# A change to a kernel

A Trainium2 kernel in raw Bass. Each change is traced through the code before it is run; then its result is given, and at the end why.

## The inputs

From the reference program:

~~~python
D_MODEL = 1024
BATCH = 1
SEQ = 512
DEPTH = 1
ATTN_HEADS = 8
ATTN_KV_HEADS = 2
ATTN_GROUP = ATTN_HEADS // ATTN_KV_HEADS
ATTN_HEAD_DIM = 64
ATTN_WIDTH = ATTN_HEADS * ATTN_HEAD_DIM
KV_WIDTH = ATTN_KV_HEADS * ATTN_HEAD_DIM
WINDOW = 128
ATTN_BLOCK = 128
HGRN_HEADS = 4
HGRN_DK = 128
HGRN_DV = 128
HGRN_WIDTH = HGRN_HEADS * HGRN_DK
HGRN_V_WIDTH = HGRN_HEADS * HGRN_DV
HGRN_CHUNK = 32
N_BRANCHES = 2
IN_WIDTH = ATTN_WIDTH + 2 * KV_WIDTH + 2 * HGRN_WIDTH + 2 * HGRN_V_WIDTH + N_BRANCHES * D_MODEL
PEER_HEADS = 8
PEER_N_KEYS = 128
PEER_N_EXPERTS = PEER_N_KEYS * PEER_N_KEYS
PEER_KEY_DIM = 128
PEER_TOPK = 16
PEER_TOKEN_BLOCK = 128
EPS = 1e-6
MASK_VALUE = -1e30
NSA_HEADS = 8
NSA_KV_GROUPS = 2
NSA_HPG = NSA_HEADS // NSA_KV_GROUPS
NSA_HEAD_DIM = 64
NSA_WIDTH = NSA_HEADS * NSA_HEAD_DIM
NSA_KV_WIDTH = NSA_KV_GROUPS * NSA_HEAD_DIM
CMP_BLOCK = 32
CMP_STRIDE = 16
CMP_HIDDEN = 128
SLC_BLOCK = 64
SLC_TOPK = 16
WINDOW_2 = 512
N_BRANCH = 3
MLA_HEADS = 8
def setup_inputs(seed=0):
    out = dict(first_inputs(seed))
    for name, value in second_inputs(seed + 1).items():
        if name != "x":
            out[name + "_2"] = value
    return out
def setup_inputs(seed=0):
    import zlib
    import numpy as np
    out = dict(_drawn_inputs(seed))
    spreads = {}
    factors = {'hgrn_lb_logits': 4.482,
     'hgrn_norm_g': 3.29,
     'norm_final_g': 2.875,
     'ada_b_2': 8.0,
     'norm_g_2': 8.0,
     'cmp_pos_2': 8.0,
     'cmp_k_w1_2': 6.258,
     'cmp_k_w2_2': 5.691,
     'q_norm_g_2': 8.0,
     'w_q_up_2': 2.933,
     'kv_norm_g_2': 8.0,
     'final_norm_g_2': 2.843}
    for name, (base, spread) in spreads.items():
        noise = np.random.default_rng([zlib.crc32(name.encode()), seed]).standard_normal(out[name].shape)
        drawn = base * np.exp(spread * noise) if base else spread * noise
        out[name] = __import__('jax').numpy.asarray(drawn.astype(out[name].dtype))
    for name, factor in factors.items():
        out[name] = (out[name] * factor).astype(out[name].dtype)
    return out
~~~

## The kernel

This version passes the check below. Parts that the changes do not touch are left out, as marked.

~~~python
from contextlib import ExitStack
import numpy as np
import concourse.bass as bass
from concourse import mybir
F32 = mybir.dt.float32
F32R = mybir.dt.float32r
BF16 = mybir.dt.bfloat16
I32 = mybir.dt.int32
U32 = mybir.dt.uint32
ALU = mybir.AluOpType
ACT = mybir.ActivationFunctionType
AX = mybir.AxisListType
P = 128
T = 512
NT = T // P
D = 1024
KD = D // P
HEADS = 8
# ... lines 19 to 21 left out
EXP_N = 128
TOPK = 16
# ... lines 24 to 53 left out
def program(nc, io):
    top = ExitStack()
    def sb(stack, name, shape, dt=F32):
        return stack.enter_context(nc.sbuf_tensor(name, shape, dt))
# ... lines 58 to 60 left out
        used.update(s.num for s in out)
# ... lines 62 to 72 left out
    ps = top.enter_context(nc.psum_tensor("ps", [P, 8, 512], F32))
# ... lines 74 to 81 left out
    def cst(name):
        a, w = CST[name]
        return cf[:, a:a + w]
# ... lines 85 to 98 left out
    class Turner:
        def __init__(self):
            self.loaded = [top.enter_context(nc.semaphore(f"tn_loaded{k}")) for k in range(3)]
            self.stored = [top.enter_context(nc.semaphore(f"tn_stored{k}")) for k in range(3)]
            self.turned = top.enter_context(nc.semaphore("tn_turned"))
# ... lines 104 to 109 left out
        def load(self, sp):
            j, n = self.n_load, len(self.src) * self.unit
            if j - self.first >= n:
                sp.wait_ge(self.turned, j - n + self.unit)
# ... lines 114 to 119 left out
        def after(self, sp):
            j = self.n_store
            k = (j - self.first) // self.unit % len(self.dst)
            sp.wait_ge(self.turned, j + self.unit)
            rows = u_rows[j * EXP_N:(j + self.unit) * EXP_N]
            for q in range(4):
                sp.dma_start(rows[:, q * 256:(q + 1) * 256].rearrange("(b l) d -> l b d", l=32),
                             self.dst[k][32 * q:32 * q + 32].rearrange("l j b k d -> l (j b) (k d)")).then_inc(self.stored[k], 16)
# ... lines 128 to 135 left out
        def turn(self, v):
# ... lines 137 to 144 left out
            nc.vector.transpose(self.dst[b][:, x], self.src[a][:, x].rearrange("p k (b l) -> p b k l", b=4)).then_inc(self.turned, 1)
# ... lines 146 to 157 left out
    class Weights:
# ... lines 159 to 167 left out
        def make_hi(self, act, i):
            act.wait_ge(self.loaded[i % RING], 16 * (i // RING + 1))
            nc.scalar.activation(self.hi[:, i % 2], self.raw[:, i % RING], ACT.Copy).then_inc(self.hi_ready, 1)
        def make_lo(self, pool, i):
            pool.wait_ge(self.hi_ready, i + 1)
            nc.gpsimd.tensor_tensor(self.lo[:, i % 2], self.raw[:, i % RING], self.hi[:, i % 2].bitcast(F32),
                                    ALU.subtract).then_inc(self.lo_ready, 1)
    def norm_stage(name, src, kt, mean, gain, shift=None, dst_hi=None, dst_lo=None, dst=None, ahead=None, store=None, keep=None):
        with ExitStack() as st:
# ... lines 177 to 186 left out
            if ahead is not None or store is not None:
                @block.sync
                def _(sp):
# ... lines 190 to 193 left out
                    if store is not None:
                        for k in range(kt):
                            sp.wait_ge(y_ready, k + 1)
                            sp.dma_start(store[:, k], dst[:, k]).then_inc(stored, 16)
                        sp.wait_ge(stored, 16 * kt)
            @block.scalar
            def _(act):
# ... lines 201 to 208 left out
                nc.scalar.activation(rstd[:], ps[:, 0], ACT.Sqrt, bias=cst("eps")).then_inc(root_ready, 1)
                if dst is None:
                    for k in range(kt):
                        act.wait_ge(y_ready, k + 1)
                        nc.scalar.activation(both(dst_hi[:, k]), normed(k), ACT.Copy).then_inc(hi_ready, 1)
# ... lines 214 to 219 left out
            def _(v):
                step = Chain(v, dve)
                def make_lo(k):
                    nc.vector.tensor_tensor(both(dst_lo[:, k]), normed(k), both(dst_hi[:, k]).bitcast(F32), ALU.subtract).then_inc(lo_dve, 1)
# ... lines 224 to 243 left out
            if dst is None:
                @block.gpsimd
                def _(pool):
# ... lines 247 to 249 left out
                    for k in range(0, kt, 2):
                        pool.wait_ge(hi_ready, k + 1)
                        nc.gpsimd.tensor_tensor(both(dst_lo[:, k]), normed(k), both(dst_hi[:, k]).bitcast(F32),
                                                ALU.subtract).then_inc(lo_pool, 1)
# ... lines 254 to 350 left out
    def attention_stage(name, jobs, units, chunks=NT, turns=0):
# ... lines 352 to 354 left out
        with ExitStack() as st:
# ... lines 356 to 360 left out
            scores_ready, negmax_ready, exp_ready, prob_ready, turned, copied, pv_done, unit_out, dve, sinkexp = sems(
# ... lines 362 to 374 left out
            def _(pe):
                def pv(g):
# ... lines 377 to 380 left out
                    pe.wait_ge(copied, last_job[g] + 1)
# ... lines 382 to 386 left out
                for i in range(n + 4):
# ... lines 388 to 399 left out
                    if i >= 3 and i - 3 < n:
# ... lines 401 to 403 left out
                        if j >= NPT:
                            pe.wait_ge(copied, j - NPT + 1)
# ... lines 406 to 408 left out
                        mm.then_inc(turned, 1)
# ... lines 410 to 450 left out
            def _(act):
                def copy(j):
                    job = jobs[j]
                    g = job["group"]
                    act.wait_ge(turned, j + 1)
# ... lines 456 to 459 left out
                    nc.scalar.activation(ptT[:, g % 2, c0:c0 + chunks, q * P:(q + 1) * P],
                                         ps[:, 3 + j % NPT, 0:chunks * P].rearrange("p (c q) -> p c q", c=chunks),
                                         ACT.Copy).then_inc(copied, 1)
                for j in range(n + 2):
                    if j < n:
                        job = jobs[j]
                        act.wait_ge(negmax_ready, j + 1)
                        if j >= NPB:
                            act.wait_ge(turned, j - NPB + 1)
# ... lines 469 to 505 left out
        for i, (name, dst) in enumerate(panels):
# ... lines 507 to 535 left out
    def running_sum(_, chain):
        src, dst = bA, bB
        for s in (1, 2, 4, 8, 16):
# ... lines 539 to 542 left out
            src, dst = dst, src
# ... lines 544 to 567 left out
    turned, last_turn = with_turns([("v", vt[:])] + [(f"hv {i}", hv[:, i]) for i in range(4)], hg[:, 2:4])
# ... lines 569 to 647 left out
    with ExitStack() as st:
        tok = sb(st, "kdec_tok", [P, HG, NT, P])
        NST = 8
# ... lines 651 to 653 left out
        S = dict(zip(names, sems(st, " ".join("hg_" + x for x in names))))
# ... lines 655 to 661 left out
        def _(act):
            for t in range(NT):
                act.wait_ge(S["turned"], t + 1)
                nc.scalar.activation(tok[:, :, t], ps[:, t % 2].rearrange("p (h d) -> p h d", h=HG), ACT.Copy).then_inc(S["tokc"], 1)
            for t in range(NT):
                act.wait_ge(S["o"], t + 1)
                nc.scalar.activation(hf[:, :, t * P:(t + 1) * P], ps[:, 6 + t % 2].rearrange("p (h s) -> p h s", h=HG),
                                     ACT.Copy).then_inc(S["oe"], 1)
        @block.vector
        def _(v):
# ... lines 672 to 674 left out
            for c in range(NC_):
                if c % 4 == 0:
# ... lines 677 to 680 left out
                    for h in range(HG):
                        ins = nc.vector.copy_predicated(at[:, t % 2, h], cst("hgrn_mask").bitcast(I32),
                                                        ps[:, 2 + t % 2, h * P:(h + 1) * P])
                    ins.then_inc(S["am"], 1)
                if c < NC_ - 1:
# ... lines 686 to 688 left out
                    if (c + 1) % 4 == 0 and c + 1 >= NST:
                        v.wait_ge(S["o"], (c + 1 - NST) // 4 + 1)
                    for h in range(HG):
# ... lines 692 to 694 left out
                        else:
                            ins = nc.vector.scalar_tensor_tensor(
                                out=state[:, (c + 1) % NST, h], in0=state[:, c % NST, h],
                                scalar=eb[:, h, c * CHUNK + CHUNK - 1:(c + 1) * CHUNK], in1=d, op0=ALU.mult, op1=ALU.add)
# ... lines 699 to 701 left out
        def _(pe):
            for t in range(NT):
# ... lines 704 to 707 left out
                mm.then_inc(S["turned"], 1)
# ... lines 709 to 723 left out
            def out(t):
# ... lines 725 to 728 left out
                for h in range(HG):
                    bank = ps[:, 6 + t % 2, h * P:(h + 1) * P]
                    nc.tensor.matmul(bank, hv[:, h, t], at[:, t % 2, h], start=True, stop=False, skip_group_check=True)
                    for c in range(4 * t, 4 * t + 4):
                        if c:
                            s = slice(CHUNK * (c % 4), CHUNK * (c % 4) + CHUNK)
                            mm = nc.tensor.matmul(bank[:, s], state[:, c % NST, h], hq[:, h, c * CHUNK:(c + 1) * CHUNK],
# ... lines 736 to 745 left out
    with ExitStack() as st:
# ... lines 747 to 750 left out
        S = dict(zip(names, sems(st, " ".join("hn_" + x for x in names))))
        block = st.enter_context(nc.Block())
        @block.scalar
        def _(act):
            nc.scalar.activation(sq[:], hf[:], ACT.Square).then_inc(S["sq"], 1)
            for h in range(HG):
# ... lines 757 to 759 left out
                nc.scalar.activation(rt[:, h % 2], ps[:, h], ACT.Sqrt, bias=cst("eps")).then_inc(S["root"], 1)
            for h in range(HG):
                act.wait_ge(S["y"], h + 1)
                nc.scalar.activation(y_hi[:, 4 + h], hg[:, h], ACT.Copy).then_inc(S["hi"], 1)
        @block.tensor
        def _(pe):
            pe.wait_ge(S["sq"], 1)
            for h in range(HG):
                nc.tensor.matmul(ps[:, h], cst("mean128"), sq[:, h], start=True, stop=True).then_inc(S["mean"], 1)
        @block.vector
        def _(v):
            step = Chain(v, S["dve"])
            for h in range(HG):
                v.wait_ge(S["root"], h + 1)
                step(nc.vector.reciprocal(rt[:, h % 2], rt[:, h % 2]))
                step(nc.vector.scalar_tensor_tensor(out=yt[:, h % 2], in0=hf[:, h], scalar=vec("hgrn_norm_g"),
                                                    in1=rt[:, h % 2], op0=ALU.mult, op1=ALU.mult))
                nc.vector.tensor_tensor(hg[:, h], hg[:, h], yt[:, h % 2], ALU.mult).then_inc(S["y"], 1)
            for h in range(HG):
                v.wait_ge(S["hi"], h + 1)
                nc.vector.tensor_tensor(y_lo[:, 4 + h], hg[:, h], y_hi[:, 4 + h].bitcast(F32), ALU.subtract).then_inc(S["lo"], 1)
# ... lines 781 to 783 left out
    with ExitStack() as st:
        ga = sb(st, "ga", [P, 2, T])
        gh = sb(st, "gh", [P, 2, T])
        part = sb(st, "part", [P, 2, T])
# ... lines 788 to 790 left out
        def merge_a(m):
            return lambda bank, chain: nc.vector.tensor_tensor(part[:, m % 2], bank, ga[:, m % 2], ALU.mult)
        def merge_h(m):
            def f(bank, chain):
                chain(nc.vector.tensor_tensor(gh[:, m % 2], bank, gh[:, m % 2], ALU.mult))
                chain(nc.vector.tensor_tensor(part[:, m % 2], part[:, m % 2], gh[:, m % 2], ALU.add))
                chain(nc.vector.tensor_copy(m_hi[:, m], part[:, m % 2]))
                return nc.vector.tensor_tensor(m_lo[:, m], part[:, m % 2], m_hi[:, m].bitcast(F32), ALU.subtract)
# ... lines 799 to 806 left out
        for m in range(KD):
            specs.append(dict(kind="T", src=(m_hi, m_lo, ALLK), on="dve", after=[31],
                              evac=lambda bank, chain, m=m: nc.vector.tensor_tensor(xT[:, m], bank, xT[:, m], ALU.add)))
# ... lines 810 to 823 left out
    HP = 2 * HEADS
    NPICK = HEADS * TOPK
    ND = 2
    TD = ND * P
    NG = NT - ND
    val = sb(pr, "val", [P, NT, HEADS, 2, TOPK])
    idx = sb(pr, "idx", [P, NT, HEADS, 2, TOPK], U32)
    rows_n2 = sb(pr, "rows_n2", [P, 2, KD, TD])
    expert = sb(pr, "expert", [P, NG, NPICK], U32)
    gate = sb(pr, "gate", [P, NT, HEADS, TOPK])
    i1T = sb(pr, "i1T", [P, TD])
    i2T = sb(pr, "i2T", [P, TD])
    gT = sb(pr, "gT", [P, TD])
    def top16(chain, n, src, values, where, rest):
        width = src(0).shape[-1]
        for half in range(2):
# ... lines 840 to 845 left out
            if half == 0:
                for r in range(n):
                    ins = nc.vector.match_replace(rest[:, r, 0:width], values(r)[:, s], src(r), -3.0e38)
                src = lambda r: rest[:, r, 0:width]
                chain(ins)
        return ins
    with ExitStack() as stq:
        NQ = 4
        q_ring = sb(stq, "q_ring", [P, NQ, T])
        keys = sb(stq, "keys", [P, HP, EXP_N])
        rest_q = sb(stq, "rest_q", [P, NT, EXP_N])
# ... lines 857 to 866 left out
        def rank(i):
            return lambda bank, chain: top16(chain, NT, lambda t: bank[:, t * P:(t + 1) * P],
                                             lambda t: val[:, t, i // 2, i % 2], lambda t: idx[:, t, i // 2, i % 2], rest_q)
# ... lines 870 to 874 left out
        norm_stage("n2", xT, KD, cst("mean1024"), lambda k: vec("norm_ffn_g", k), dst_hi=act_hi, dst_lo=act_lo, ahead=weights, keep=rows_n2)
# ... lines 876 to 880 left out
        for kind, i in order:
            if kind == "q":
                pre = [place["s", i - NQ]] if i >= NQ else []
                specs.append(use("T", "act", a_copy(q_ring[:, i % NQ]), pre=pre))
            else:
                specs.append(dict(kind="X", pe=scores(i), on="dve", evac=rank(i), after=[place["q", i]]))
        tsrc = sb(stq, "tsrc3", [P, 2, 2, KD, P])
        tdst = sb(stq, "tdst3", [P, 2, 2, 4, KD, 32])
        turner.begin([tsrc[:, k] for k in range(2)], [tdst[:, k] for k in range(2)], 2, T_PQ)
        panel_stage("pq", PAN["peerq"], with_side(specs, lambda u, s: 1 * (s["on"] == "dve")), weights=weights)
        with nc.Block() as block:
            @block.sync
            def _(sp):
                turner.drain(sp)
# ... lines 895 to 913 stand in the diff
            for n, w in names:
# ... lines 915 to 926 stand in the diff
            at += w
        w_rank = at - x0
        at = x0
        for n, w in (("stage", 2 * EXP_N * TS), ("rowm", 2 * TB * EXP_N), ("colm", 2 * TB * EXP_N)):
            size[n] = (at, w)
            at += w
        w_gates = at - x0
        at = x0
        for n, w in (("vd", RJ * D), ("gj", 2 * GB * TD), ("ulate", (NU - U_EARLY) * D), ("vlate", 4 * D)):
# ... lines 936 to 943 stand in the diff
            x = arena[:, a:a + w]
            return x if dt == F32 else x.bitcast(dt)
        hrows = cut("hrows").rearrange("p (t d) -> p t d", d=D)
        ud = cut("ud").rearrange("p (r k e) -> p r k e", r=RJ, e=P)
        junk = cut("junk", BF16).rearrange("p (x d) -> p x d", d=D)
        acc = cut("acc").rearrange("p (t d) -> p t d", d=D)
        park = cut("park").rearrange("p (r t) -> p r t", t=TD)
# ... lines 951 to 959 stand in the diff
        best = cut("best").rearrange("p (h k) -> p h k", h=HEADS)
        pos = cut("pos", U32).rearrange("p (h k) -> p h k", h=HEADS)
        posh = cut("posh", U32).rearrange("p (a h k) -> p a h k", a=2, h=HEADS)
        posx = cut("posx").rearrange("p (a n) -> p a n", a=4)
        posf = cut("posf").rearrange("p (a n) -> p a n", a=2)
        ptile = cut("ptile").rearrange("p (x a n) -> p x a n", x=2, a=2)
        turn_in = cut("turn_in").rearrange("p (a t n) -> p a t n", a=2, t=ND)
        stage = cut("stage").rearrange("p (b c t) -> p b c t", b=2, c=EXP_N)
        rowm = cut("rowm").rearrange("p (b x e) -> p b x e", b=2, x=TB)
        colm = cut("colm").rearrange("p (b x e) -> p b x e", b=2, x=TB)
        vd = cut("vd").rearrange("p (r d) -> p r d", r=RJ)
        gj = cut("gj").rearrange("p (r s c t) -> p r s c t", r=2, s=NST, c=GB)
        gates_m = gates.rearrange("c r t -> (c r t)")[0:NST * P * EXP_N * TS].rearrange("(s r c t) -> s r c t", s=NST, r=P, c=EXP_N)
        ada_w = cut("ada_w").rearrange("p (x i k e) -> p x i k e", x=2, i=4, k=KD)
        ada_row = cut("ada_row")[0:1].rearrange("p (x n) -> p x n", x=2)
        c_act = sb(st, "c_act", [P, KD])
        out_ab = cut("park")[:, 0:ND * D].rearrange("p (t d) -> p t d", d=D)
        gsum = sb(st, "gsum", [P, NT, HEADS])
# ... lines 978 to 984 stand in the diff
        stored = sems(st, "gx_stored0 gx_stored1")
        ada_loaded = sems(st, "gx_ada_loaded0 gx_ada_loaded1")
        u_landed = sems(st, " ".join(f"gx_u_landed{k}" for k in range(NU)))
        v_landed = sems(st, " ".join(f"gx_v_landed{k}" for k in range(NV)))
        ud_landed = sems(st, " ".join(f"gx_ud_landed{k}" for k in range(RJ)))
        vd_landed = sems(st, " ".join(f"gx_vd_landed{k}" for k in range(RJ)))
        gj_landed = sems(st, " ".join(f"gx_gj_landed{k}" for k in range(2)))
        block = st.enter_context(nc.Block())
        v_rows = io["v"].rearrange("c r d -> (c r) d")
        @block.sync
        def _(sp):
            def load_u(j):
                if j >= RJ:
                    sp.wait_ge(S["h"], j - RJ + 1)
                sp.dma_start(ud[:, j % RJ], io["u"][j]).then_inc(ud_landed[j % RJ], 16)
            for j in range(RJ):
                load_u(j)
            for g in range(6):
                if g >= 2:
# ... lines 1004 to 1012 stand in the diff
                sp.wait_ge(stored[b], 16 * NST // 2)
            for j in range(EXP_N):
                if j % GB == 0:
                    b = j // GB
                    if b >= 2:
                        sp.wait_ge(S["w"], (b - 1) * GB)
                    sp.dma_start(gj[:, b % 2], gates_m[:, :, j:j + GB].rearrange("s r c t -> r s (c t)")).then_inc(gj_landed[b % 2], 16)
                if j >= RJ:
                    sp.wait_ge(S["out"], j - RJ + 1)
                sp.dma_start(vd[:, j % RJ], io["v"][j]).then_inc(vd_landed[j % RJ], 16)
                if j + NPK < EXP_N:
                    load_u(j + NPK)
        @block.gpsimd
        def _(pool):
            def fetch(dst, table, n, landed):
                t, k = divmod(n, NPICK)
                nc.gpsimd.indirect_dma_start(
                    out=dst, out_offset=None, in_=table,
                    in_offset=bass.IndirectOffsetOnAxis(ap=expert[:, t, k:k + 1], axis=0)).then_inc(landed, 16)
            def fetch_u(n):
                if n % NPICK == 0:
                    pool.wait_ge(S["expert"], n // NPICK + 1)
                if n == U_EARLY:
                    for b in range(2):
                        pool.wait_ge(stored[b], 16 * NST // 2)
                if n >= NU:
                    pool.wait_ge(S["dot"], n - NU + 1)
                fetch(u_slot[n % NU], u_rows, n, u_landed[n % NU])
            def fetch_v(n):
                if n == 0:
                    pool.wait_ge(S["hrows"], NG)
                if n >= NV:
                    pool.wait_ge(S["pv"], n - NV + 1)
                fetch(v_slot[n % NV], v_rows, n, v_landed[n % NV])
            for n in range(U_EARLY):
                fetch_u(n)
                if n >= LAG:
                    fetch_v(n - LAG)
            for n in range(U_EARLY, NP_ + LAG):
                if n < NP_:
                    fetch_u(n)
                fetch_v(n - LAG)
        @block.vector
        def _(v):
# ... lines 1057 to 1063 stand in the diff
                                                  val[:, t, :, 0, a0:a1].unsqueeze(3).broadcast_to(shape),
                                                  val[:, t, :, 1, 0:nb].unsqueeze(2).broadcast_to(shape), ALU.add)
                step(ins)
                step(top16(step, HEADS, lambda h: cand[:, h], lambda h: best[:, h], lambda h: pos[:, h], rest))
                nc.vector.tensor_tensor(gate[:, t], best, best[:, :, 0:1].broadcast_to([P, HEADS, TOPK]),
                                        ALU.subtract).then_inc(S["shifted"], 1)
                nc.vector.tensor_scalar(posh[:, 0], pos, 4, None, ALU.logical_shift_right)
                nc.vector.tensor_copy(posx[:, 2], pos.rearrange("p h k -> p (h k)"))
                step(nc.vector.tensor_scalar(posh[:, 1], pos, 2, None, ALU.logical_shift_right))
                step(nc.vector.tensor_copy(posx[:, 0:2], posh.rearrange("p a h k -> p a (h k)")))
                step(nc.vector.tensor_scalar(posx[:, 1], posx[:, 1], 12.0, None, ALU.subtract))
                step(nc.vector.tensor_tensor(posf[:, 0], posx[:, 0], posx[:, 1], ALU.max))
                step(nc.vector.tensor_scalar(posx[:, 3], posf[:, 0], 4.0, 48.0, ALU.mult, ALU.add))
# ... lines 1077 to 1091 stand in the diff
                step(nc.vector.tensor_reduce(gsum[:, t], gate[:, t], AX.X, ALU.add))
# ... lines 1093 to 1102 stand in the diff
                    step(ins)
                    nc.vector.scalar_tensor_tensor(out=expert[:, t - ND], in0=ptile[:, x % 2, 1], scalar=float(EXP_N), in1=ptile[:, x % 2, 0],
                                                   op0=ALU.mult, op1=ALU.add).then_inc(S["expert"], 1)
            for x in range(NT):
                rank(x)
                if x:
                    finish(x - 1)
            finish(NT - 1)
            a, b = VEC["ada_b"][0], VEC["norm_g_2"][0]
            v.wait_ge(S["ada_columns"], 6)
            step(nc.vector.tensor_tensor(mod[:], ps[:, 7, 0:24], vecs[:, a:a + 24], ALU.add))
            step(nc.vector.tensor_scalar(gain2[:], mod[:, 8:16], 1.0, None, ALU.add))
            nc.vector.tensor_tensor(gain2[:], gain2[:], vecs[:, b:b + KD], ALU.mult)
            v.wait_ge(S["turned"], 1)
            for a, dst in enumerate((i1T, i2T, gT)):
                ins = nc.vector.tensor_copy(dst[:], ps[:, 4 + a, 0:TD])
            ins.then_inc(S["copied_t"], 1)
            v.wait_ge(S["copied_t"], 1)
            iota = cst("iota")
            for n in range(NSTEP):
                if n >= 2:
                    v.wait_ge(S["built"], n - 1)
                s = slice(n * TB, (n + 1) * TB)
                nc.vector.tensor_tensor(rowm[:, n % 2], iota.unsqueeze(1).broadcast_to([P, TB, EXP_N]),
                                        i1T[:, s].unsqueeze(2).broadcast_to([P, TB, EXP_N]), ALU.is_equal).then_inc(S["rowhot"], 1)
                for x in range(TB):
                    c = n * TB + x
                    ins = nc.vector.tensor_scalar(colm[:, n % 2, x], iota, i2T[:, c:c + 1], gT[:, c:c + 1], ALU.is_equal, ALU.mult)
                ins.then_inc(S["colhot"], 1)
            def weigh_panel(j):
                v.wait_ge(S["dgelu"], j + 1)
                b = j // GB
                v.wait_ge(gj_landed[b % 2], 16 * (b // 2 + 1))
                w = park[:, j % NPK].rearrange("p (s t) -> p s t", s=NST)
                nc.vector.tensor_tensor(w, w, gj[:, b % 2, :, j % GB], ALU.mult).then_inc(S["w"], 1)
            def dot(n):
                g, x = divmod(n, G)
                if n == 0:
                    v.wait_ge(S["hrows"], NG)
                if x == 0 and g >= 2:
                    v.wait_ge(S["gelu"], g - 1)
                v.wait_ge(u_landed[n % NU], 16 * (n // NU + 1))
                if n >= 2:
                    v.wait_ge(S["dot"], n - 1)
                nc.vector.tensor_tensor_reduce(out=junk[:, n % 2], in0=u_slot[n % NU], in1=hrows[:, n // NPICK], scale=1.0, scalar=0.0,
                                               op0=ALU.mult, op1=ALU.add, accum_out=dots[:, g % 2, x:x + 1]).then_inc(S["dot"], 1)
            def weigh(g):
                t, k = ND + g // PERT, G * (g % PERT)
# ... lines 1151 to 1155 left out
            def add_row(n):
                t, k = divmod(n, NPICK)
                g, x = divmod(n, G)
                v.wait_ge(S["weight"], g + 1)
                v.wait_ge(v_landed[n % NV], 16 * (n // NV + 1))
                row, by, out = v_slot[n % NV], wt[:, g % 3, x:x + 1], acc[:, t]
                if k == 0:
                    nc.vector.tensor_scalar(out, row, by, None, ALU.mult).then_inc(S["pv"], 1)
                else:
                    v.wait_ge(S["pv"], n)
                    nc.vector.scalar_tensor_tensor(out=out, in0=row, scalar=by, in1=out, op0=ALU.mult, op1=ALU.add).then_inc(S["pv"], 1)
            def add(x):
                t = (ND, 0, 1, ND + 1)[x]
                v.wait_ge(S["oturn"], x + 1)
                for c in range(2):
                    dst = xT[:, 4 * c:4 * c + 4, t * P:(t + 1) * P]
                    ins = nc.vector.tensor_tensor(dst, ps[:, 2 - 2 * (x % 2) + c].rearrange("p (m q) -> p m q", m=4), dst, ALU.add)
                ins.then_inc(S["oadd"], 1)
            weigh_panel(0)
            for g in range(EXP_N + 2):
                if g + 1 < EXP_N:
                    weigh_panel(g + 1)
                for x in range(G):
                    if g >= 2:
                        add_row(G * (g - 2) + x)
                    if g < EXP_N:
                        dot(G * g + x)
                if 1 <= g <= EXP_N:
                    weigh(g - 1)
                if g == PERT + 8:
                    add(0)
            for x in range(1, NT):
                add(x)
        @block.scalar
        def _(act):
            for t in range(NG):
                act.wait_ge(S["hturn"], t + 1)
                for c in range(2):
                    ins = nc.scalar.activation(hrows[:, t].rearrange("p (q k l) -> p k q l", q=4, l=32)[:, 4 * c:4 * c + 4],
                                               ps[:, 4 + 2 * t + c].rearrange("p (k q l) -> p k q l", k=4, l=32), ACT.Copy)
                ins.then_inc(S["hrows"], 1)
            def gate_exp(x):
                t = ORD[x]
                act.wait_ge(S["shifted"], x + 1)
                nc.scalar.activation(gate[:, t], gate[:, t], ACT.Exp).then_inc(S["expd"], 1)
            a = VEC["c"][0]
            nc.scalar.activation(c_act[:], vecs[:, a:a + KD], ACT.Silu).then_inc(S["c_act"], 1)
            for g in range(6):
                act.wait_ge(S["ada_rows"], g + 1)
                if g >= 2:
                    act.wait_ge(S["ada_columns"], g - 1)
                nc.scalar.activation(ada_row[:, g % 2], ps[0:1, 2 + g % 2], ACT.Copy).then_inc(S["ada_copied"], 1)
                if g in (2, 5):
                    gate_exp(0 if g == 2 else 1)
            def panel(j):
                act.wait_ge(S["h"], j + 1)
                if j == 0:
                    act.wait_ge(S["ada_columns"], 6)
# ... lines 1214 to 1220 stand in the diff
            for n in range(NSTEP):
                act.wait_ge(S["built"], n + 1)
# ... lines 1223 to 1230 stand in the diff
                    act.wait_ge(S["weight"], j - 1)
                nc.scalar.activation(ge[:, j % 2], dots[:, j % 2], ACT.Gelu).then_inc(S["gelu"], 1)
                if j + NPK < EXP_N:
                    panel(j + NPK)
            act.wait_ge(S["out"], EXP_N)
            for t in range(ND):
                for c in range(2):
                    ins = nc.scalar.activation(out_ab[:, t, c * T:(c + 1) * T], ps[:, 4 + 2 * t + c], ACT.Copy)
                ins.then_inc(S["osum"], 1)
        @block.tensor
        def _(pe):
            for t in range(NG):
                for m in range(KD):
# ... lines 1244 to 1256 stand in the diff
                if j == 0:
                    pe.wait_ge(S["copied_t"], 1)
                for t in range(ND):
                    for c in range(2):
                        mm = nc.tensor.matmul(ps[:, 4 + 2 * t + c], park[:, j % NPK, t * P:(t + 1) * P], vd[:, j % RJ, c * T:(c + 1) * T],
                                              start=j == 0, stop=j == EXP_N - 1)
                mm.then_inc(S["out"], 1)
            def turn(a, src):
                for t in range(ND):
                    mm = nc.tensor.transpose(ps[:, 4 + a, t * P:(t + 1) * P], src(t), ident)
                return mm
            def turn_out(x):
                t = (ND, 0, 1, ND + 1)[x]
                if x >= 2:
                    pe.wait_ge(S["oadd"], x - 1)
                if t < ND:
                    pe.wait_ge(S["osum"], t + 1)
                    if x == 1:
                        pe.wait_ge(S["dgelu"], EXP_N)
                else:
                    pe.wait_ge(S["pv"], (t - ND + 1) * NPICK)
                src = out_ab[:, t] if t < ND else acc[:, t - ND]
# ... lines 1279 to 1281 left out
            pe.wait_ge(S["hrows"], NG)
            pe.wait_ge(S["c_act"], 1)
            def columns(g):
                pe.wait_ge(S["ada_copied"], g + 1)
                for i in range(4):
                    mm = nc.tensor.matmul(ps[:, 7, 4 * g + i:4 * g + i + 1], ada_row[:, g % 2, i * P:(i + 1) * P], ident[0:1, 0:1],
                                          start=True, stop=True)
                mm.then_inc(S["ada_columns"], 1)
            for g in range(6):
                pe.wait_ge(ada_loaded[g % 2], 64 * (g // 2 + 1))
                if g >= 2:
                    pe.wait_ge(S["ada_copied"], g - 1)
                for k in range(KD):
                    mm = nc.tensor.matmul(ps[0:1, 2 + g % 2], c_act[:, k:k + 1], ada_w[:, g % 2, :, k], start=k == 0, stop=k == KD - 1)
                mm.then_inc(S["ada_rows"], 1)
# ... lines 1297 to 1303 stand in the diff
            turn(1, lambda t: turn_in[:, 1, t])
            pe.wait_ge(S["gates"], ND + 1)
            turn(2, lambda t: gate[:, t].rearrange("p h k -> p (h k)")).then_inc(S["turned"], 1)
            for n in range(NSTEP):
                pe.wait_ge(S["rowhot"], n + 1)
                pe.wait_ge(S["colhot"], n + 1)
                if n >= 2:
                    pe.wait_ge(S["copied"], n - 1)
# ... lines 1312 to 1317 stand in the diff
                if j + NPK < EXP_N:
                    hidden(j + NPK)
                if j == PERT + 6:
                    turn_out(0)
            for x in range(1, NT):
                turn_out(x)
    pr.close()
    recycle()
    if io["stop"] == "peer":
        return
    act_hi = sb(top, "act_hi2", [P, KD, T], F32R)
    act_lo = sb(top, "act_lo2", [P, KD, T], F32R)
    act_src = (act_hi, act_lo, ALLK)
    norm_stage("nf", xT, KD, cst("mean1024"), lambda k: vec("norm_final_g", k), dst=xT)
# ... lines 1332 to 1342 left out
    with ExitStack() as st:
# ... lines 1344 to 1368 left out
        def angles(inv):
            def f(_, chain):
                chain.eng.wait_ge(pos_loaded, 16)
                chain(nc.vector.tensor_copy(tmp[:, 0], posi[:]))
                for k in range(2):
                    ins = nc.vector.tensor_scalar(ang[:, k], tmp[:, 0], cst(inv), None, ALU.mult)
                chain(ins)
                for k in range(2):
                    ins = nc.vector.tensor_scalar(turn[:, k], ang[:, k], 1 / TWO_PI, 0.25 * k, ALU.mult, ALU.add)
                chain(ins)
                chain(nc.vector.tensor_scalar(turn[:], turn[:], MAGIC, MAGIC, ALU.add, ALU.subtract))
                for c in (C1, C2, C3):
                    chain(nc.vector.scalar_tensor_tensor(out=ang[:], in0=turn[:], scalar=-c, in1=ang[:], op0=ALU.mult, op1=ALU.add))
                chain(nc.vector.tensor_scalar(ang[:, 1], ang[:, 1], float(np.pi / 2), None, ALU.add))
# ... lines 1383 to 1386 left out
        def rotated(x, rows=slice(0, P), k=0, slot=0):
            def f(bank, chain):
                nc.vector.tensor_tensor(tmp[rows, slot], bank[rows], tabs[rows, k], ALU.mult)
                chain(nc.vector.tensor_tensor(x, x, tabs[rows, k + 1], ALU.mult))
                return nc.vector.tensor_tensor(x, x, tmp[rows, slot], ALU.add)
            return f
        def rope_use(name, x, of, slot):
            return emit("rope " + name, "dve", lambda bank: nc.tensor.matmul(bank, cst("rot64"), x, start=True, stop=True),
                        rotated(x, slot=slot), [of], "sin64", of)
        def blocks(a, src):
            def f(bank, chain):
                chain.eng.wait_ge(cmp_loaded, 48)
                for parity in range(2):
                    rows = slice(64 * parity, 64 * parity + 64)
                    for g in range(2):
                        of = (src if g == parity else bank)[rows].rearrange("p (n s two) -> p two s n", s=8, two=2)[:, parity]
                        for half in range(2):
                            pairs = slice(8 * half, 8 * half + 8)
                            ins = nc.vector.tensor_tensor(kb[rows, a, pairs, g], of[:, :, half:half + NCMP],
                                                          cpos[rows, pairs].unsqueeze(2).broadcast_to([64, 8, NCMP]), ALU.add)
                return ins
            return f
        def exchanged(src):
            return lambda bank: nc.tensor.matmul(bank, cst("exchange"), src[:], start=True, stop=True)
# ... lines 1411 to 1416 left out
        def hidden(bank, chain):
            for a in range(2):
                ins = nc.scalar.activation(hid[:, a, :, 0:NCMP], bank[:, a * 64:a * 64 + 2 * NCMP].rearrange("p (g n) -> p g n", g=2), ACT.Silu)
            return ins
# ... lines 1421 to 1429 left out
        def rope_cmp(bank, chain):
# ... lines 1431 to 1433 left out
            return nc.vector.tensor_tensor(kcr[:, 0:NCMP], kcr[:, 0:NCMP], ktmp[:, 0:NCMP], ALU.add)
# ... lines 1435 to 1443 left out
        def cmp_less_max(q, g):
            def f(bank, chain):
                s4 = bank[:, 0:128].rearrange("p (h k) -> p h k", h=4)
                top = stat[:, q, 0, 4 * g:4 * g + 4]
                chain(nc.vector.tensor_reduce(top, s4, AX.X, ALU.max))
                return nc.vector.tensor_tensor(sc[:, q, 4 * g:4 * g + 4], s4, top.unsqueeze(2).broadcast_to([P, 4, 32]), ALU.subtract)
            return f
        def cmp_normed(_, chain):
            flat_stat = lambda i: stat[:, :, i]
            chain(nc.vector.tensor_reduce(flat_stat(1), sc[:], AX.X, ALU.add))
            chain(nc.vector.reciprocal(flat_stat(2), flat_stat(1)))
            gates = glt[:, :, 0:24].rearrange("p q (h b) -> p q h b", b=3)[:, :, :, 0]
            nc.vector.tensor_tensor(flat_stat(3), flat_stat(2), gates, ALU.mult)
            mask = cst("cmp_mask").rearrange("p (q k) -> p q k", q=NT).unsqueeze(2).broadcast_to([P, NT, 8, 32])
            chain(nc.vector.tensor_tensor(sc[:], sc[:], mask, ALU.mult))
            return nc.vector.tensor_tensor(sc[:], sc[:], stat[:, :, 3].unsqueeze(3).broadcast_to([P, NT, 8, 32]), ALU.mult)
# ... lines 1460 to 1465 left out
        def latent_mean(sq, mean):
            def f(bank):
                for k, x in enumerate(sq):
                    mm = nc.tensor.matmul(bank, cst(mean), x, start=k == 0, stop=k == len(sq) - 1)
# ... lines 1470 to 1478 left out
        def root_of(dst):
            return lambda bank, c: nc.scalar.activation(dst, bank, ACT.Sqrt, bias=cst("eps"))
# ... lines 1481 to 1489 left out
        specs += [emit("hidden", "act", first_layer, hidden, ["kb", "vb"], "clear")]
# ... lines 1491 to 1493 left out
        specs += [emit("cmp keys", "dve", cmp_keys, lambda bank, c: nc.vector.tensor_copy(kcr[:], bank[:, 0:32]), ["hidden"]),
                  emit("cmp values", "dve", cmp_values, lambda bank, c: nc.vector.tensor_copy(vcr[:].rearrange("p g d -> p (g d)"), bank[:, 0:128]),
                       ["hidden"])]
        specs += [use("T", "dve", v_copy(kr2[:]), name="kr"), rope_use("ks", ks2[:], "ks", 0),
                  emit("rope cmp", "dve", lambda bank: nc.tensor.matmul(bank[:, 0:32], cst("rot64"), kcr[:], start=True, stop=True),
# ... lines 1499 to 1507 left out
        specs += [emit("rope kr", "dve", lambda bank: nc.tensor.matmul(bank[rope_kr], cst("rot32")[rope_kr], kr2[rope_kr], start=True, stop=True),
# ... lines 1509 to 1521 left out
        specs += [emit(f"cmp turned {g}", "act", cmp_turn(g), lambda bank, c, g=g: nc.scalar.activation(pcT[:, g], bank, ACT.Copy), ["cmp normed"])
# ... lines 1523 to 1525 left out
        norm_stage("n3", xT, KD, cst("mean1024"), lambda k: gain2[:, k:k + 1], shift=lambda k: mod[:, k:k + 1],
# ... lines 1527 to 1534 left out
    with ExitStack() as st:
# ... lines 1536 to 1539 left out
        with nc.Block() as block:
# ... lines 1541 to 1549 left out
            def _(pe):
                pe.wait_ge(ld, 32)
                def rotate(h):
# ... lines 1553 to 1555 left out
                    nc.tensor.matmul(ps[64:96, 6 + h % 2], cst("rot32")[64:96], qm[64:96, h], start=True, stop=True).then_inc(rt, 1)
# ... lines 1557 to 1573 left out
            def _(act):
                for h in range(HEADS):
                    act.wait_ge(qp, h + 1)
                    nc.scalar.activation(qm[0:96, h], ps[0:96, h % 2], ACT.Copy).then_inc(qe, 1)
                    act.wait_ge(kp, h + 1)
                    nc.scalar.activation(km[0:64, h], ps[0:64, 2 + h % 2], ACT.Copy).then_inc(ke, 1)
                for t in range(NT):
                    act.wait_ge(vp, t + 1)
                    nc.scalar.activation(vm[:, t], ps[:, 4 + t % 2], ACT.Copy).then_inc(ve, 1)
            @block.vector
            def _(v):
                step = Chain(v, dve)
                r = slice(64, 96)
                for h in range(HEADS):
# ... lines 1588 to 1590 left out
                    nc.vector.tensor_tensor(qm[r, h], qm[r, h], tmp[r, h % 2], ALU.add).then_inc(ap, 1)
# ... lines 1592 to 1697 left out
def lay_out(a):
# ... lines 1699 to 1703 left out
    part = [w[:, o[i]:o[i + 1]] for i in range(9)]
# ... lines 1705 to 1713 left out
    part = [w[:, o[i]:o[i + 1]] for i in range(13)]
# ... lines 1715 to 1749 left out
def build(nc, shapes, stop=""):
    io = {"stop": stop}
    for name, (shape, dt) in shapes.items():
        io[name] = nc.dram_tensor("in_" + name, shape, dt, kind="ExternalInput").ap()
    io["out"] = nc.dram_tensor("out_0", [P, KD, T], F32, kind="ExternalOutput").ap()
    io["gates"] = nc.dram_tensor("gates", [EXP_N, P, T], F32, kind="Internal").ap()
# ... lines 1756 to 1764 left out
~~~

## The check

Each version is built for the chip and then run in the instruction-level simulator with its race detector on. The run must end, and the outputs must be finite and agree with the reference within bounds. A version can fail by a data race, a semaphore race, a deadlock, NaN or inf, wrong values, a read of memory that it has not written, or a refusal by the build. The simulator fills memory that was never written with NaN and refuses most reads of bytes that still belong to an earlier tile. The race detector takes semaphore waits and drains, with what follows from them, as order. Queue order serves between TensorE's matmuls and transposes, except in the row-tile case below; on another engine it does not order a compute instruction's write after an earlier compute instruction's read, whatever the distance. It also counts as data races, when nothing orders them, two engines on one PSUM bank and 32-partition quadrant, reads included; two matmuls from different row tiles of one tiling mode into one bank and quadrant; and two Pool instructions in which different Q7 cores both read or both write the same 16 partitions, the cores being counted from each operand's start partition. A wait on an engine's compute instruction covers its earlier compute instructions. Most reads of SBUF or PSUM bytes last written under another tensor's name are refused, padding included.

## Change 1, to the kernel above

~~~diff
--- before.py
+++ after.py
@@ -895,19 +895,21 @@
     acts.close()
     gates = io["gates"]
     with ExitStack() as st:
-        NU, NV = 6, 10
-        U_EARLY, V_EARLY = 4, 2
+        NU, U_EARLY = 8, 6
         LAG = 2
         G = 2
         NP_ = NG * NPICK
         PERT = NPICK // G
         RJ = 3
         GB = 4
-        NPK = 47
+        NPK_A, NPK_B = 16, 16
+        NPK = NPK_A + NPK_B
         TB, TS = 4, 32
         NSTEP, PER, NST = TD // TB, TS // TB, TD // TS
+        BETWEEN, PART = NSTEP // NPK_B, 2
         ORD = list(range(ND, ND + 1)) + list(range(ND)) + list(range(ND + 1, NT))
         NCAND = 4 * TOPK + 4 * (TOPK - 4)
+        STRIDE = 8.0 * EXP_N
         size = {}
         def layout(names):
             at = 0
@@ -915,12 +917,12 @@
                 size[n] = (at, w)
                 at += w
             return at
-        W_FIX = layout([("hrows", NG * D), ("ud", RJ * D), ("junk", D), ("acc", NG * D), ("urow", U_EARLY * D),
-                        ("park", NPK * TD), ("turn_in", 2 * ND * NPICK)])
+        W_FIX = layout([("hrows", NG * D), ("ud", RJ * D), ("urow", U_EARLY * D),
+                        ("vrow", 2 * D), ("junk", D), ("acc", NG * D), ("park", NPK * TD), ("turn_in", 2 * ND * NPICK)])
         top_of = {}
         x0 = W_FIX
         at = x0
-        for n, w in (("onehot", 2 * 2 * HEADS * TOPK * TOPK), ("idf", 2 * HEADS * 2 * TOPK), ("rest", HEADS * NCAND), ("cand", HEADS * NCAND),
+        for n, w in (("far", 2 * 2 * HEADS * TOPK * TOPK), ("idf", 2 * HEADS * 2 * TOPK), ("rest", HEADS * NCAND), ("cand", HEADS * NCAND),
                      ("best", HEADS * TOPK), ("pos", HEADS * TOPK), ("posh", 2 * HEADS * TOPK), ("posx", 4 * HEADS * TOPK),
                      ("posf", 2 * HEADS * TOPK), ("ptile", 2 * 2 * NPICK)):
             size[n] = (at, w)
@@ -936,8 +938,8 @@
             size[n] = (at, w)
             at += w
         w_late = at - x0
-        size["ada_w"] = (size["park"][0], 8 * D)
-        size["ada_row"] = (size["park"][0] + 8 * D, 2 * T)
+        size["ada_w"] = (size["junk"][0], 8 * D)
+        size["ada_row"] = (size["junk"][0] + 8 * D, 2 * T)
         arena = sb(st, "arena", [P, x0 + max(w_rank, w_gates, w_late)])
         def cut(name, dt=F32):
             a, w = size[name]
@@ -951,9 +953,10 @@
         u_slot = [cut("urow")[:, k * D:(k + 1) * D] for k in range(U_EARLY)]
         u_slot += [cut("ulate")[:, k * D:(k + 1) * D] for k in range(NU - U_EARLY)]
         v_slot = [rows_n2[:, 1, 4 * k:4 * k + 4].rearrange("p k t -> p (k t)") for k in range(2)]
+        v_slot += [cut("vrow")[:, k * D:(k + 1) * D] for k in range(2)]
         v_slot += [cut("vlate")[:, k * D:(k + 1) * D] for k in range(4)]
         NV = len(v_slot)
-        onehot = cut("onehot").rearrange("p (x a h k j) -> p x a h k j", x=2, a=2, h=HEADS, k=TOPK)
+        far = cut("far").rearrange("p (x a h k j) -> p x a h k j", x=2, a=2, h=HEADS, k=TOPK)
         idf = cut("idf").rearrange("p (x h a k) -> p x h a k", x=2, h=HEADS, a=2)
         rest = cut("rest").rearrange("p (h c) -> p h c", h=HEADS)
         cand = cut("cand").rearrange("p (h c) -> p h c", h=HEADS)
@@ -978,7 +981,7 @@
         dots = sb(st, "dots", [P, 2, G])
         ge = sb(st, "ge", [P, 2, G])
         wt = sb(st, "wt", [P, 3, G])
-        names = ("eq shifted expd gates expert picked turned copied_t dve rowhot colhot built copied "
+        names = ("shifted expd gates expert picked turned copied_t dve rowhot colhot built copied "
                  "hturn hrows dot gelu weight pv h dgelu w out osum oturn oadd "
                  "c_act ada_rows ada_copied ada_columns")
         S = dict(zip(names.split(), sems(st, " ".join("gx_" + x for x in names.split()))))
@@ -1004,9 +1007,11 @@
                     sp.wait_ge(S["ada_rows"], g - 1)
                 for i in range(4):
                     sp.dma_start(ada_w[:, g % 2, i], io["panels"][PAN["ada"] + 4 * g + i]).then_inc(ada_loaded[g % 2], 16)
-            for j in range(RJ, NPK):
+            for j in range(RJ, NPK_A + RJ):
                 load_u(j)
             for s in range(NST):
+                for j in range(NPK_A + RJ + s * NPK_B // NST, min(NPK, NPK_A + RJ + (s + 1) * NPK_B // NST)):
+                    load_u(j)
                 sp.wait_ge(S["copied"], (s + 1) * PER)
                 sp.dma_start(gates_m[s], stage[:, s % 2]).then_inc(stored[s % 2], 16)
             for b in range(2):
@@ -1057,7 +1062,10 @@
             step = Chain(v, S["dve"])
             def rank(x):
                 t = ORD[x]
-                nc.vector.tensor_copy(idf[:, x % 2], idx[:, t])
+                step(nc.vector.tensor_copy(idf[:, x % 2], idx[:, t]))
+                nc.vector.scalar_tensor_tensor(out=idf[:, x % 2].rearrange("p h a k -> p (h a) k"),
+                                               in0=cst("iota16").unsqueeze(1).broadcast_to([P, 2 * HEADS, TOPK]), scalar=STRIDE,
+                                               in1=idf[:, x % 2].rearrange("p h a k -> p (h a) k"), op0=ALU.mult, op1=ALU.add)
                 for a0, a1, nb, at in ((0, 4, TOPK, 0), (4, TOPK, 4, 4 * TOPK)):
                     shape = [P, HEADS, a1 - a0, nb]
                     ins = nc.vector.tensor_tensor(cand[:, :, at:at + (a1 - a0) * nb].rearrange("p h (a b) -> p h a b", b=nb),
@@ -1077,15 +1085,12 @@
                 step(nc.vector.scalar_tensor_tensor(out=posx[:, 3], in0=posf[:, 0], scalar=16.0, in1=posx[:, 3],
                                                     op0=ALU.mult, op1=ALU.min))
                 step(nc.vector.tensor_tensor(posf[:, 1], posx[:, 2], posx[:, 3], ALU.subtract))
+                step(nc.vector.tensor_scalar(posf[:], posf[:], STRIDE, None, ALU.mult))
                 for a in range(2):
-                    ins = nc.vector.tensor_tensor(onehot[:, x % 2, a].rearrange("p h k j -> p (h k) j"),
-                                                  posf[:, a].unsqueeze(2).broadcast_to([P, HEADS * TOPK, TOPK]),
-                                                  cst("iota16").unsqueeze(1).broadcast_to([P, HEADS * TOPK, TOPK]), ALU.is_equal)
+                    ins = nc.vector.tensor_tensor(far[:, x % 2, a], idf[:, x % 2, :, a].unsqueeze(2).broadcast_to([P, HEADS, TOPK, TOPK]),
+                                                  posf[:, a].rearrange("p (h k) -> p h k", h=HEADS).unsqueeze(3).broadcast_to(
+                                                      [P, HEADS, TOPK, TOPK]), ALU.subtract)
                 step(ins)
-                for a in range(2):
-                    ins = nc.vector.tensor_tensor(onehot[:, x % 2, a], onehot[:, x % 2, a],
-                                                  idf[:, x % 2, :, a].unsqueeze(2).broadcast_to([P, HEADS, TOPK, TOPK]), ALU.mult)
-                ins.then_inc(S["eq"], 1)
             def finish(x):
                 t = ORD[x]
                 v.wait_ge(S["expd"], x + 1)
@@ -1093,10 +1098,10 @@
                 step(nc.vector.reciprocal(gsum[:, t], gsum[:, t]))
                 nc.vector.tensor_tensor(gate[:, t], gate[:, t], gsum[:, t].unsqueeze(2).broadcast_to([P, HEADS, TOPK]),
                                         ALU.mult).then_inc(S["gates"], 1)
-                v.wait_ge(S["eq"], x + 1)
                 for a in range(2):
                     dst = turn_in[:, a, t] if t < ND else ptile[:, x % 2, a]
-                    ins = nc.vector.tensor_reduce(dst, onehot[:, x % 2, a].rearrange("p h k j -> p (h k) j"), AX.X, ALU.add)
+                    ins = nc.vector.tensor_reduce(dst, far[:, x % 2, a].rearrange("p h k j -> p (h k) j"), AX.X, ALU.min,
+                                                  apply_absolute_value=True)
                 if t < ND:
                     ins.then_inc(S["picked"], 1)
                 else:
@@ -1214,7 +1219,7 @@
                 if j >= NPK:
                     act.wait_ge(S["out"], j - NPK + 1)
                 nc.scalar.activation(park[:, j % NPK], ps[:, j % 2, 0:TD], ACT.Gelu).then_inc(S["dgelu"], 1)
-            for j in range(NPK):
+            for j in range(NPK_A):
                 panel(j)
                 if j in (5, 13):
                     gate_exp(2 if j == 5 else 3)
@@ -1223,8 +1228,11 @@
                 s = n // PER
                 if n % PER == 0 and s >= 2:
                     act.wait_ge(stored[s % 2], 16 * (s // 2))
-                nc.scalar.activation(stage[:, s % 2, :, n % PER * TB:(n % PER + 1) * TB].rearrange("p c t -> p t c"),
-                                     ps[:, 2 + n % 2].rearrange("p (t c) -> p t c", t=TB), ACT.Copy).then_inc(S["copied"], 1)
+                nc.scalar.activation(stage[:, s % 2, :, n % PER * TB:(n % PER + 1) * TB],
+                                     ps[:, 2 + n % 2].rearrange("p (t c) -> p c t", t=TB), ACT.Copy).then_inc(S["copied"], 1)
+                if n % BETWEEN == 0 and n:
+                    panel(NPK_A + n // BETWEEN - 1)
+            panel(NPK - 1)
             for j in range(EXP_N):
                 act.wait_ge(S["dot"], G * (j + 1))
                 if j >= 2:
@@ -1244,13 +1252,15 @@
                     mm = nc.tensor.transpose(ps[:, 4 + 2 * t + m // 4, (m % 4) * P:(m % 4 + 1) * P],
                                              rows_n2[:, 1, m, t * P:(t + 1) * P], ident)
                 mm.then_inc(S["hturn"], 1)
-            def hidden(j):
-                pe.wait_ge(ud_landed[j % RJ], 16 * (j // RJ + 1))
-                if j >= 2:
-                    pe.wait_ge(S["dgelu"], j - 1)
-                for k in range(KD):
+            def hidden(j, part=range(KD)):
+                if part[0] == 0:
+                    pe.wait_ge(ud_landed[j % RJ], 16 * (j // RJ + 1))
+                    if j >= 2:
+                        pe.wait_ge(S["dgelu"], j - 1)
+                for k in part:
                     mm = nc.tensor.matmul(ps[:, j % 2, 0:TD], ud[:, j % RJ, k], rows_n2[:, 0, k], start=k == 0, stop=k == KD - 1)
-                mm.then_inc(S["h"], 1)
+                if part[-1] == KD - 1:
+                    mm.then_inc(S["h"], 1)
             def outputs(j):
                 pe.wait_ge(S["w"], j + 1)
                 pe.wait_ge(vd_landed[j % RJ], 16 * (j // RJ + 1))
@@ -1297,7 +1307,7 @@
                 if g:
                     columns(g - 1)
             columns(5)
-            for j in range(NPK):
+            for j in range(NPK_A):
                 hidden(j)
             pe.wait_ge(S["picked"], ND)
             turn(0, lambda t: turn_in[:, 0, t])
@@ -1312,6 +1322,9 @@
                 for x in range(TB):
                     mm = nc.tensor.matmul(ps[:, 2 + n % 2, x * P:(x + 1) * P], rowm[:, n % 2, x], colm[:, n % 2, x], start=True, stop=True)
                 mm.then_inc(S["built"], 1)
+                if n % PART == PART - 1:
+                    k = KD // (BETWEEN // PART) * (n % BETWEEN // PART)
+                    hidden(NPK_A + n // BETWEEN, range(k, k + KD // (BETWEEN // PART)))
             pe.wait_ge(S["copied"], NSTEP)
             for j in range(EXP_N):
                 outputs(j)
~~~

### Trace

1. Hunks in order.
 - Constants: NU 6→8, U_EARLY 4→6, V_EARLY gone, NPK 47→16+16, BETWEEN = 64//16 = 4, PART = 2, STRIDE = 1024.
 - Arena layout: `urow` is 6·D, new `vrow` 2·D, `junk` and `acc` come after it, and `onehot` becomes `far`.
 - `ada_w`/`ada_row` now start at `junk`.
 - Two `vrow` slots join `v_slot`.
 - Semaphore `eq` is removed.
 - The sync queue loads u panels between gate stores.
 - `rank`/`finish` pick by distance and absolute minimum instead of by one-hot sum.
 - ACT runs 16 panels first and 16 among the gate copies; the stage copy is iterated `p c t`.
 - `hidden` takes a part; PE runs halves of it in banks 0/1 between gate matmuls in banks 2/3.

2. Space. Fixed part in words: old 12·1024 + 47·256 + 512 = 24832; new 16·1024 + 32·256 + 512 = 25088. `w_rank` is 12288, `w_gates` 10240 and `w_late` 3072+2048+2048+4096 = 11264 on both sides, so the arena grows by 256 words, 1 KiB. The widths of `cf` and `vecs` are left out, so the total cannot be formed. Semaphores change by +2 (u), +2 (v, from 6 real slots to 8), −1 (`eq`).

3. Does the ada overlay collide? It spans `junk` (1024), `acc` (2048) and park words 0..5119; `ada_row` takes park words 5120..6143, so slots 0..23. The end, 9216, is below 11264 where `turn_in` begins, so `finish` writes elsewhere. `panel(0)` waits `ada_columns` 6, hence after all reads of `ada_w` and `ada_row`. DVE writes `junk` in `dot` and `acc` in `add_row`, both after `v.wait_ge(S["ada_columns"], 6)`. `urow` and `vrow` lie below `junk`, so early gathers do not touch it. All cuts share the name `arena`. Closed.

4. Gather slots. Early u gathers n = 0..5 use the six `urow` slots. Early `fetch_v(n - LAG)` covers 0..3, slots `rows_n2[:, 1]` and `vrow`; `fetch_v(0)` waits `hrows` NG, so the PE transposes that read `rows_n2[:, 1]` are done. `fetch_u(6)`, the first `ulate` slot, waits both `stored` at 64, and `fetch_v(4)` follows in the same stream. `stored` implies `copied` 64 and `built` 64, so stage, rowm and colm are free.
 Can Pool and DVE lock? At Pool step n, `fetch_u(n)` waits dot ≥ n−7 and `fetch_v(n-2)` waits pv ≥ n−9. `dot(n-8)` is preceded by `add_row(n-12)`, whose row was fetched at step n−10. `add_row(n-10)` precedes `dot(n-6)` and needs only rows fetched earlier. Progress holds.

5. Picking, values. `idf` becomes 1024·j + idx_j with idx in 0..127. `posf` holds positions 0..15, scaled by 1024. `far[h,k,j]` = 1024·(j−sel) + idx_j. At j = sel it is idx; elsewhere its magnitude is at least 1024−127 = 897. The minimum of absolute values is therefore idx. The largest value is 15·1024+127 = 15487, exact in fp32. Index 0 gives 0. Selection is right if the absolute value precedes the minimum, which is what `apply_absolute_value=True` says; whether the builder accepts it with `ALU.min` is on no printed line, and the Trainium skill does not say.

6. Picking, shapes. `idf[:, x % 2]` is [P,8,2,16], contiguous, so `(h a)` merges to 16, matching iota16 broadcast to [P,16,16]. `far` is [P,8,16,16]; in0 has h step 32, k step 0, j step 1; in1 has h 16, k 1, j 0. Three free dimensions each. All of it is SBUF over all partitions.

7. Picking, order on DVE. Copy to `idf` is stepped, as the in-place scalar_tensor_tensor needs. That instruction is itself unstepped; is `far` reading it raw? The `step(ins)` on the candidates follows, and a wait on an engine's compute instruction covers its earlier compute instructions. `posf[:, 1]` is stepped, the scaling is stepped, and both `far` writes end in `step(ins)`. So removing `v.wait_ge(S["eq"], x + 1)` loses nothing. Reuse: rank(x) writes `far[x%2]` after many steps that follow finish(x−2)'s reduces, and `posf` after rank(x−1)'s stepped reads. `idf[x%2]` was last read by rank(x−2)'s stepped subtraction. The body of `Chain` is left out; its use everywhere is increment then wait. Closed.

8. PE parts. With PART 2, n=1 gives k = 4·0, `hidden(16, 0..3)`; n=3 gives k = 4, `hidden(16, 4..7)` and the `h` increment to 17. n=33 and 35 do panel 24; n=61 and 63 do panel 31, bringing h to 32. `start` falls only at k=0 and `stop` at k=7. The open group sits in bank 0 or 1, while the interposed starts hit banks 2/3. By the Trainium skill's PSUM page a first_mm clears bits only in its own bank and quadrants, so the sum survives. The wait for `ud` and `dgelu` is at the part containing k=0; the second half needs no more.

9. ACT pairing. At n=4 `panel(16)` waits h 17, met after PE n=3. At n=60 `panel(30)` waits h 31, from n=59; then `panel(31)`. PE `hidden(18)` at n=9 waits dgelu 17, which ACT gives after copy 4. `hidden(31)` at n=61 waits dgelu 30, panel 29 at n=56. Bank j%2 is thus read before being rewritten. Gate banks keep `copied` ≥ n−1. `gate_exp(2)` and `(3)` at j = 5 and 13 stay inside the first 16 panels, before PE waits `picked`. Closed without a cycle.

10. Sync queue. First run loads u 3..18; `load_u(18)` waits h 16, met by the first 16 panels. s=0 loads 19, 20, the latter waiting h 18 (PE n=7), then the store waits copied 8. s=3 loads 25, 26: h 24 at n=31, store at copied 32. s=6 loads 31 alone: h 29 at n=51; s=7 is range(33, 32), empty.
 Does PE starve? `hidden(19)` at n=13 needs load 19, waiting h 17 only. `hidden(21)` at n=21 needs load 21, issued after store 0. `hidden(31)` at n=61 follows store 5, copied 48. ACT at n=16 waits stored[0] 16, after copied 8; at n=56 it waits stored[1] 48, stores 1, 3, 5. Then `load_u(32)` at j=0 continues the sequence, so no panel is skipped or doubled. Each `ud` slot has one load in flight, since its reload waits h of the panel that used it.

11. Main loop with 32 slots. `panel(j+32)` waits out j+1, and PE issues `outputs(j)` before `hidden(j+32)`; `hidden(j+32)` waits dgelu j+31, given by ACT at loop j−1. `turn_out(0)` at j=70 waits pv 128, reached at g=65, before DVE needs `oturn` at g=72. `out_ab` covers slots 0..7, written after out 128.

12. Stage copy. Both sides are [P,128,4]; element (c,t) comes from t·128+c as before, so gate values are unchanged.

13. Weighing. No race, cycle or wrong value has appeared. The riskiest new access is the subtraction that reads the stride-added `idf`, closed by `step(ins)` on the candidate sums; the next is the interleaved `hidden` parts, closed by the separate banks and the `dgelu` wait. What remains is the reduce flag's acceptance and the 1 KiB of growth. The forecast is a pass.

Verdict before the run: it passes the check (chance of passing: 82 in 100).

### Result

The version passed the check. It also gave the right result on a Trainium2 chip.

## Why change 1 passed

A near version failed with a data race:

~~~text
RaceCondition: Single-core race (core 0)
WRITE(arena) without proper synchronization with prior op WRITE(arena) which is DVE instruction #907, but this WRITE is only synchronized with DVE instructions through #851.
Prior Instruction I-8707 : DVE TensorTensor wait:S[gx_dve]>=14 out=[dt.float32@arena_set+25088:[[37376, 128], [1, 2048]]] in=[dt.float32@arena_set+33280:[[37376, 128], [32, 8], [0, 16], [1, 16]], dt.float32@arena_set+36608:[[37376, 128], [1, 128], [0, 16]]] op=AluOpType.subtract 
[cut]
~~~

From that version to this one:

~~~diff
--- before.py
+++ after.py
@@ -918,6 +918,6 @@
                 at += w
             return at
-        W_FIX = layout([("hrows", NG * D), ("ud", RJ * D), ("junk", D), ("acc", NG * D), ("urow", U_EARLY * D),
-                        ("vrow", 2 * D), ("park", NPK * TD), ("turn_in", 2 * ND * NPICK)])
+        W_FIX = layout([("hrows", NG * D), ("ud", RJ * D), ("urow", U_EARLY * D),
+                        ("vrow", 2 * D), ("junk", D), ("acc", NG * D), ("park", NPK * TD), ("turn_in", 2 * ND * NPICK)])
         top_of = {}
         x0 = W_FIX
@@ -939,6 +939,6 @@
             at += w
         w_late = at - x0
-        size["ada_w"] = (size["park"][0], 8 * D)
-        size["ada_row"] = (size["park"][0] + 8 * D, 2 * T)
+        size["ada_w"] = (size["junk"][0], 8 * D)
+        size["ada_row"] = (size["junk"][0] + 8 * D, 2 * T)
         arena = sb(st, "arena", [P, x0 + max(w_rank, w_gates, w_late)])
         def cut(name, dt=F32):
~~~

The easiest place to break was the scratch overlay for the ada panels. It needs `8 * D` + `2 * T` = 9216 words. Before the change, `park` had 47·256 = 12032 words and held it. With `NPK` at 32, `park` has only 8192.

In the near version, `park` starts at 16384, so `ada_w` ends at 24576. `ada_row` then covers 24576..25599: its slot 0 lies on `turn_in`, and its slot 1 on the first 512 words of `far` at 25088. The message's prior write is that `far` subtraction, out at `arena_set+25088`. The second write is cut. It is likely ScalarE's `nc.scalar.activation(ada_row[:, g % 2], ...)` at an odd g. Its only wait on DVE progress would be through `gate_exp`'s `shifted`, which precedes the `far` writes.

This version keeps it right with `size["ada_w"] = (size["junk"][0], 8 * D)` and with `junk`, `acc` and `park` adjacent. The overlay runs from 13312 to 22528, below `turn_in` at 24576. The later users wait: `panel` has `act.wait_ge(S["ada_columns"], 6)`, and DVE waits on the same count before `dot` and `add_row`.

The deciding rule comes from the check's text and the message: writes by two engines to the same bytes need a semaphore order.

The trace in hindsight. The forecast was right. Step 3 decided it: it placed the overlay over `junk`, `acc` and `park`, compared its end 9216 with `turn_in` at 11264, and named the `ada_columns` waits. Step 13 nevertheless ranked the `idf` read as riskiest, where the near run points to the overlay.

Step 11 is false in "given by ACT at loop j−1". The count j+31 is reached by `panel(j + 30)`, issued at loop j−2; the conclusion stands.

The result settles the open doubts of steps 5 and 2: `apply_absolute_value=True` with `ALU.min` is accepted and gives right values, and the 1 KiB growth fits. Step 7 rested on `Chain`, whose body is left out.

To carry over. When a buffer that hosts a scratch overlay is shrunk, recompute the overlay's end against the next region in the arena, and check that every region it covers is first written after the overlay's last reader.
